# A change to a kernel

A Trainium2 kernel in raw Bass. Each change is traced through the code before it is run; then its result is given, and at the end why.

## The inputs

From the reference program:

~~~python
D_MODEL = 2048
BATCH = 1
SEQ = 256
DEPTH = 1
N_BRANCH = 4
MIX_W = D_MODEL // 4
POOL_GROUPS = 4
POOL_WINDOWS = (2, 4, 8, 16)
POOL_GC = MIX_W // POOL_GROUPS
POOL_OUT = D_MODEL // POOL_GROUPS
CONF_W = MIX_W
CONF_KERNEL = 31
SC_W = MIX_W
SC_KERNEL = 3
FN_GROUPS = 4
FN_GC = MIX_W // FN_GROUPS
OFF_A = 0
OFF_B = OFF_A + MIX_W
OFF_C = OFF_B + 2 * CONF_W
OFF_D = OFF_C + 3 * SC_W
OFF_G = OFF_D + MIX_W
N_IN = OFF_G + N_BRANCH * D_MODEL
N_GROUPS = 4
EXPERTS_PER_GROUP = 8
N_EXPERTS = N_GROUPS * EXPERTS_PER_GROUP
TOP_K = 2
D_EXPERT = D_MODEL // 4
EXPERT_BLOCK = 128
EPS = 1e-6
kernel_name = "hybrid_pool_conformer_shortconv_fnet_hmoe_adaln"
_drawn_inputs = setup_inputs
def setup_inputs(seed: int = 0) -> dict:
    key = jax.random.key(seed)
    ks = iter(jax.random.split(key, 32))
    L, D = DEPTH, D_MODEL
    def nrm(shape, scale):
        return jax.random.normal(next(ks), shape, jnp.float32) * scale
    return {
        "x": nrm((BATCH, SEQ, D), 1.0),
        "c": nrm((BATCH, D), 1.0),
        "ada_w": nrm((L, D, 6 * D), 0.5 * D ** -0.5),
        "ada_b": nrm((L, 6 * D), 0.01),
        "norm1_g": 1.0 + nrm((L, D), 0.02),
        "w_in": nrm((L, D, N_IN), D ** -0.5),
        "pool_w": nrm((L, POOL_GROUPS, POOL_GC, POOL_OUT), POOL_GC ** -0.5),
        "pool_scale": 1.0 + nrm((L, D), 0.02),
        "conf_dw_w": nrm((L, CONF_KERNEL, CONF_W), CONF_KERNEL ** -0.5),
        "conf_dw_b": nrm((L, CONF_W), 0.01),
        "conf_ln_g": 1.0 + nrm((L, CONF_W), 0.02),
        "conf_ln_b": nrm((L, CONF_W), 0.01),
        "conf_w_out": nrm((L, CONF_W, D), CONF_W ** -0.5),
        "sc_conv_w": nrm((L, SC_KERNEL, SC_W), SC_KERNEL ** -0.5),
        "sc_w_out": nrm((L, SC_W, D), SC_W ** -0.5),
        "fnet_w_out": nrm((L, MIX_W, D), MIX_W ** -0.5),
        "w_o": nrm((L, D, D), D ** -0.5),
        "norm2_g": 1.0 + nrm((L, D), 0.02),
        "rg_w": nrm((L, D, N_GROUPS), D ** -0.5),
        "rg_b": nrm((L, N_GROUPS), 0.01),
        "re_w": nrm((L, D, N_EXPERTS), D ** -0.5),
        "re_b": nrm((L, N_EXPERTS), 0.01),
        "exp_w1": nrm((L, N_EXPERTS, D, D_EXPERT), D ** -0.5),
        "exp_w3": nrm((L, N_EXPERTS, D, D_EXPERT), D ** -0.5),
        "exp_w2": nrm((L, N_EXPERTS, D_EXPERT, D), D_EXPERT ** -0.5),
        "final_g": 1.0 + nrm((D,), 0.02),
    }
def setup_inputs(seed=0):
    import zlib
    import numpy as np
    out = dict(_drawn_inputs(seed))
    spreads = {}
    factors = {'pool_scale': 16.62,
     'conf_dw_b': 8.0,
     'conf_ln_g': 21.099,
     'conf_ln_b': 34.809,
     'rg_b': 22.033,
     're_b': 30.777,
     'final_g': 7.459,
     'norm2_g': 4.314}
    for name, (base, spread) in spreads.items():
        noise = np.random.default_rng([zlib.crc32(name.encode()), seed]).standard_normal(out[name].shape)
        drawn = base * np.exp(spread * noise) if base else spread * noise
        out[name] = __import__('jax').numpy.asarray(drawn.astype(out[name].dtype))
    for name, factor in factors.items():
        out[name] = (out[name] * factor).astype(out[name].dtype)
    return out
~~~

## The kernel

This version passes the check below. Parts that the changes do not touch are left out, as marked.

~~~python
from contextlib import ExitStack
# ... lines 2 to 7 stand in the diff
AX_X = mybir.AxisListType.X
P = 128
D = 2048
S = 256
KT = D // P
TT = S // P
MIX = D // 4
MT = MIX // P
N_BRANCH = 4
GROUPS, PER_GROUP = 4, 8
NE = GROUPS * PER_GROUP
F = D // 4
FT = F // P
# ... lines 21 to 23 left out
OFF_A, OFF_B, OFF_C, OFF_D, OFF_G = 0, MIX, 3 * MIX, 6 * MIX, 7 * MIX
SLOT = 4096
N_SLOT = 7
W_SLOTS = 4
BW = 4
ADA_SLOTS = 2
# ... lines 30 to 44 stand in the diff
          exp_w2, final_g, keep_consts, mix_consts, iota_const, out):
    with ExitStack() as ctx:
        def sb(name, shape, dt=F32):
# ... lines 48 to 53 stand in the diff
        r_m = sb("r_m", [P, 4096 + 2048 + 2176 + 2048])
        r_c = sb("r_c", [P, N_MIXC])
        keep = sb("keep", [P, N_KEEP])
        col = sb("col", [P, N_COL])
        mod = sb("mod", [P, 6, KT])
        scale1 = sb("scale1", [P, KT])
        scale2 = sb("scale2", [P, KT])
        ccol = sb("ccol", [P, KT])
        stat = sb("stat", [P, 32])
        def slot(s):
            return ring[:, s, :]
        hT = r_h[:, :].rearrange("p (c t) -> p c t", c=KT)
        x1 = r_h[:, :].rearrange("p (t d) -> p t d", t=TT)
        brT = r_b[:, :].rearrange("p (b c t) -> p b c t", b=N_BRANCH, c=MT)
        xn2 = r_b[:, :].rearrange("p (t d) -> p t d", t=TT)
# ... lines 69 to 77 left out
        diag = r_m[:, 6144:6144 + 2048].rearrange("p (c k) -> p c k", c=KT)
        junk = r_m[:, 6144:6144 + 2048]
        acc = r_m[:, 8320:8320 + 2048]
        iota = r_m[:, 8320:8320 + 512]
        YS = r_m[:, 0:KT * PADDED].rearrange("p (c j) -> p c j", c=KT)
# ... lines 83 to 96 stand in the diff
        crow = ring[0:KT, 0, 384:512]
        lg = sb("lg", [P, TT, 36])
        lrow = sb("lrow", [1, 36])
        ra = sb("ra", [P, TT, 4, PER_GROUP])
        m1 = sb("m1", [P, TT, 4, PER_GROUP])
        m2 = sb("m2", [P, TT, 4, PER_GROUP])
        r8 = sb("r8", [P, TT, 5, PER_GROUP])
# ... lines 104 to 111 stand in the diff
        const_in = sem("const_in")
        mixc_in = sem("mixc_in")
        x_loaded = sem("x_loaded")
        ada_in = [sem(f"ada_in{i}") for i in range(ADA_FIRST)]
        ada2_in = [sem(f"ada2_in{i}") for i in range(ADA_SLOTS)]
# ... lines 117 to 128 left out
        y_done = sem("y_done")
# ... lines 130 to 149 left out
        x1_ready = sem("x1_ready")
        xn2_ready = sem("xn2_ready")
        h2_t = sem("h2_t")
# ... lines 153 to 156 left out
        mask_ready = sem("mask_ready")
        pos_done = sem("pos_done")
        cnt_ready = sem("cnt_ready")
        start_done = sem("start_done")
        table_ready = sem("table_ready")
# ... lines 162 to 179 stand in the diff
        comb_done = sem("comb_done")
        x2_ready = sem("x2_ready")
        sq_done = sem("sq_done")
        fin_ready = sem("fin_ready")
        fg_in = sem("fg_in")
        out_done = sem("out_done")
        acc_step = sem("acc_step")
# ... lines 187 to 192 left out
        out_v = out.rearrange("(t p) d -> p t d", p=P)
        e1_v = exp_w1.rearrange("e (k p) n -> e p k n", p=P)
        e3_v = exp_w3.rearrange("e (k p) n -> e p k n", p=P)
        e2_v = exp_w2.rearrange("e (k p) n -> e p k n", p=P)
# ... lines 197 to 208 left out
        def _(sp):
            def load_ada(v, k, s, done):
                sp.dma_start(slot(s).rearrange("p (k n) -> p k n", k=2),
                             ada_v[:, 2 * k:2 * k + 2, bass.ds(v * D, D)]).then_inc(done, 16)
# ... lines 213 to 216 left out
            sp.dma_start(x_in, x_v).then_inc(x_loaded, 16)
            for n in range(ADA0):
                if n >= ADA_FIRST:
                    sp.wait_ge(acc_step, 2 * (n - ADA_FIRST + 1))
                load_ada(n // 8, n % 8, 3 + n % ADA_FIRST, ada_in[n % ADA_FIRST])
            sp.wait_ge(cols_ready, 2)
            for q in range(G0):
                if q == 3:
                    sp.wait_ge(acc_step, 2 * (13))
                if q >= W_SLOTS:
                    sp.wait_ge(w_used, q - W_SLOTS + 1)
                load_w(q, q % 2, UNIT_COLS[q // 2])
            def gate_loads(g, i):
                for j in range(4):
                    if j == 0 and g is None:
                        sp.wait_ge(acc_step, 2 * (14))
                        sp.dma_start(slot(BW)[:, 0:2048].rearrange("p (q n) -> p q n", q=4),
                                     pool_w.rearrange("q c n -> c q n")).then_inc(bw_in, 16)
                    elif j % 2 == 0 and g is not None:
                        sp.wait_ge(y_done, 4 * g + j)
# ... lines 237 to 239 left out
                    for half in range(2):
                        q = 2 * j + half
                        sp.wait_ge(w_used, G0 + q - W_SLOTS + 1 + 8 * i)
                        load_w(G0 + q, half, OFF_G + j * MIX + i * D)
                    for k in (2 * j, 2 * j + 1):
                        sp.wait_ge(acc_step, 2 * (ADA0 + k - ADA_SLOTS + 1 + 8 * i))
# ... lines 246 to 249 left out
            for n in range(8):
                if n == 2:
                    sp.wait_ge(w_used, 2 * (UNITS))
                    sp.dma_start(x1, x_v).then_inc(x_again, 16)
                if n == 3:
                    sp.wait_ge(mod_ready, 6)
                    sp.dma_start(iota, iota_const).then_inc(iota_in, 16)
                    sp.dma_start(rw[:, :, 0:4], rg_w.rearrange("(k p) n -> p k n", p=P)).then_inc(iota_in, 16)
                    sp.dma_start(rw[:, :, 4:36], re_w.rearrange("(k p) n -> p k n", p=P)).then_inc(iota_in, 16)
# ... lines 259 to 295 stand in the diff
            pe.wait_ge(const_in, 16 * 13)
            nc.tensor.transpose(ps[:, 7, 0:128], prow[:, 0, :], ident)
            nc.tensor.transpose(ps[:, 7, 128:168], prow[0:40, 1, :], ident[0:40, 0:40])
            nc.tensor.transpose(ps[:, 7, 168:168 + CONF_K * MT], prow[0:CONF_K * MT, 2, :],
                                ident[0:CONF_K * MT, 0:CONF_K * MT])
            nc.tensor.transpose(ps[:, 7, 320:336], crow, ident[0:KT, 0:KT]).then_inc(cols_t, 1)
# ... lines 302 to 310 left out
            def sum_ada(n, bank):
                pe.wait_ge(acc_step, 16 * (n + 1))
# ... lines 313 to 409 left out
            with pe.Fori(1, N_BRANCH) as g:
                for j in range(4):
# ... lines 412 to 428 left out
                    last.then_inc(y_done, 1)
# ... lines 430 to 454 left out
            pe.wait_ge(x1_ready, 8)
            for t in range(TT):
                pe.wait_ge(xn2_ready, t + 1)
            for b in range(8):
# ... lines 459 to 462 left out
                last.then_inc(h2_t, 1)
# ... lines 464 to 472 left out
            mall = ra[:, :, :, :].rearrange("p t g e -> p t (g e)")
            mm(ps[:, 1, 0:32], tri, mall[:, 0, :], start=True, stop=True)
            mm(ps[:, 1, 32:64], ones, mall[:, 0, :], start=True, stop=False)
            mm(ps[:, 1, 32:64], tri, mall[:, 1, :], start=False, stop=True)
            mm(ps[0:32, 2, 0:P], mall[:, 0, :], ones, start=True, stop=False)
# ... lines 478 to 535 stand in the diff
                    pe.wait_ge(yT_savedV, 1)
                if i >= 2:
                    pe.wait_ge(yT_savedA, i - 1)
                    pe.wait_ge(yT_savedV, i)
                for k in range(KT):
# ... lines 541 to 556 left out
        def _(act):
            A = nc.scalar.activation
# ... lines 559 to 572 left out
            for dst, src in small:
                act.dma_start(dst, src).then_inc(const_in, 16)
# ... lines 575 to 579 left out
            A(stat[:, 2:4], stat[:, 2:4], ACT.Sqrt).then_inc(root_done, 1)
            act.wait_ge(root_done, 1)
            for t in range(TT):
                A(x_in[:, t, :], x_in[:, t, :], ACT.Copy, scale=stat[:, 2 + t:3 + t]).then_inc(xn_ready, 1)
            for b in range(8):
                act.wait_ge(xT_done, b + 1)
                A(r_h[:, b * 512:(b + 1) * 512], ps[:, b, :], ACT.Copy).then_inc(xT_saved, 1)
# ... lines 587 to 593 left out
            A(tmp[0], ps[:, 0:2, :], ACT.Sigmoid).then_inc(unit_saved, 1)
            act.wait_ge(w_used, 2 * (3))
            act.wait_ge(unit_saved, 2)
            A(tmp[0], ps[:, 0:2, :], ACT.Copy).then_inc(unit_saved, 1)
            act.wait_ge(conv_done, 2)
            act.wait_ge(sc_done, 1)
            A(pq[:, :, 0:S], brT[:, 1, :, :], ACT.Square).then_inc(ln_step, 1)
            act.wait_ge(inv_ready, 2)
            A(tmp[1][:, 0:S], tmp[1][:, 0:S], ACT.Sqrt).then_inc(root_done, 1)
# ... lines 603 to 608 left out
            A(tmp[0], ps[:, 4:6, :], ACT.Copy).then_inc(unit_saved, 1)
            act.wait_ge(w_used, 2 * (7))
            A(tmp[1], ps[:, 0:2, :], ACT.Copy).then_inc(unit_saved, 1)
            for q in range(4):
                act.wait_ge(dft_done, q + 1)
                act.wait_ge(ln_sum, 2)
                A(pq[:, q, :], ps[:, (2, 3, 6, 7)[q], :], ACT.Copy).then_inc(dft_saved, 1)
            act.wait_ge(pool_done, 1)
            A(r_b[:, 0:1024], ps[:, 0:2, :], ACT.Copy).then_inc(pool_ready, 1)
            def gate(done, n, y_before):
                act.wait_ge(w_used, 2 * (done))
                act.wait_ge(y_saved, y_before)
                A(tmp[n % 2], ps[:, u_bank(n):u_bank(n) + 2, :], ACT.Sigmoid).then_inc(unit_saved, 1)
            for j in range(4):
                gate(N_UNIT + j + 1, N_UNIT + j, max(j - 1, 0))
                if j == 0:
                    act.wait_ge(dft_done, 5)
                    A(r_b[:, 3072:4096], ps[:, 2:4, :], ACT.Copy).then_inc(dft_saved, 1)
# ... lines 627 to 631 left out
            A(gt1row, ps[:, 4:8, :], ACT.Copy).then_inc(row_saved, 1)
            for t in range(TT):
                act.wait_ge(x1_ready, 4 * t + 4)
                act.wait_ge(sq_done, 2 + t)
                A(junk, x1[:, t, :], ACT.Square, accum_out=stat[:, 4 + t:5 + t]).then_inc(sq_done, 1)
            for t in range(TT):
                r = stat[:, 6 + t:7 + t]
                act.wait_ge(inv_ready, 3 + t)
# ... lines 640 to 645 stand in the diff
                    A(h2T[:, k, :], tiles(b, 1)[:, k % 2, :], ACT.Identity, bias=mod[:, SH2, k:k + 1],
                      scale=scale2[:, k:k + 1]).then_inc(h2_ready, 1)
            act.wait_ge(r_ask, 1)
# ... lines 649 to 672 stand in the diff
                act.wait_ge(yT_done, i + 1)
                A(yn[:, i, 0:1024], ps[:, b:b + 2, :], ACT.Copy).then_inc(yT_savedA, 1)
            for t in range(TT):
                for n in range(4):
# ... lines 677 to 683 stand in the diff
        @block.vector
        def _(v):
            V = nc.vector
            steps = [0]
            def step(ins):
                steps[0] += 1
                ins.then_inc(chain_v, 1)
                v.wait_ge(chain_v, steps[0])
# ... lines 692 to 697 left out
            V.reciprocal(stat[:, 2:4], stat[:, 2:4]).then_inc(inv_ready, 1)
            def ada_chunk(s, k, first):
                w = slot(s).rearrange("p (k n) -> p k n", k=2)
                for i in range(2):
                    kk = 2 * k + i
# ... lines 703 to 708 left out
            for n in range(ADA0):
# ... lines 710 to 712 left out
                for i, ins in enumerate(ada_chunk(3 + n % ADA_FIRST, n % 8, n % 8 == 0)):
                    ins.then_inc(acc_step, 1)
                    v.wait_ge(acc_step, 2 * n + i + 1)
                if n % 8 == 7:
                    m = n // 8
                    v.wait_ge(summed, m + 1)
                    V.tensor_tensor(mod[:, m, :], ps[:, 2, 0:KT], col[:, C_ADA + m * KT:C_ADA + (m + 1) * KT],
                                    ALU.add).then_inc(mod_ready, 1)
            v.wait_ge(mod_ready, 2)
            V.scalar_tensor_tensor(out=scale1[:, :], in0=mod[:, SC1, :], scalar=1.0, in1=col[:, C_N1:C_N1 + KT],
                                   op0=ALU.add, op1=ALU.mult).then_inc(cols_ready, 1)
            V.memset(r_m[:, 6144:6144 + MT * (S + CONF_K - 1) + MT * (S + SC_K - 1)], 0.0).then_inc(cols_ready, 1)
# ... lines 725 to 728 left out
            v.sem_inc(unit_saved, 1)
# ... lines 730 to 767 left out
            V.tensor_tensor(brT[:, 1, :, :], brT[:, 1, :, :], mrow.unsqueeze(1).broadcast_to([P, MT, S]),
                            ALU.subtract).then_inc(conv_done, 1)
            v.wait_ge(w_used, 2 * (5))
            V.tensor_tensor(brT[:, 2, :, :], tiles(0), z, ALU.mult).then_inc(unit_saved, 1)
            v.wait_ge(ln_sum, 2)
            step(V.tensor_scalar(mrow, ps[:, y_bank(4), 0:S], 1.0 / MIX, EPS, ALU.mult, ALU.add))
            v.sem_inc(ln_step, 1)
            V.reciprocal(mrow, mrow).then_inc(inv_ready, 1)
            v.wait_ge(root_done, 2)
            V.tensor_tensor(brT[:, 1, :, :], brT[:, 1, :, :], mrow.unsqueeze(1).broadcast_to([P, MT, S]),
                            ALU.mult).then_inc(conv_done, 1)
            def ada_two(i, j):
                for k in (2 * j, 2 * j + 1):
# ... lines 781 to 783 left out
                    for a, ins in enumerate(ada_chunk(5 + k % 2, k, k == 0)):
                        ins.then_inc(acc_step, 1)
                        v.wait_ge(acc_step, 2 * ADA0 + 2 * k + a + 1 + 16 * i)
            for j in range(4):
                n = N_UNIT + j
                ada_two(0, j)
                v.wait_ge(y_done, j + 1)
# ... lines 791 to 796 left out
            with v.Fori(1, N_BRANCH) as g:
                v.wait_ge(summed, 2 + g)
                V.tensor_tensor(mod[:, bass.ds(g + 1, 1), :].rearrange("p a k -> p (a k)"), ps[:, y_bank(N_UNIT), 0:KT],
                                col[:, bass.ds(C_ADA + (g + 1) * KT, KT)], ALU.add).then_inc(mod_ready, 1)
                for j in range(4):
                    n = N_UNIT + j
                    ada_two(g, j)
                    v.wait_ge(y_done, 4 * g + j + 1)
                    v.wait_ge(unit_saved, n + 1 + 4 * g)
                    gy = tmp[n % 2]
                    V.tensor_tensor(gy, ps[:, y_bank(n):y_bank(n) + 2, :].rearrange("p b n -> p (b n)"), gy,
                                    ALU.mult).then_inc(merge_step, 1)
# ... lines 809 to 811 left out
                    V.tensor_tensor(m, m, gy, ALU.add).then_inc(y_saved, 1)
            v.wait_ge(mod_ready, 5)
            v.wait_ge(dft_done, 5)
            V.tensor_tensor(diag, ident.unsqueeze(1).broadcast_to([P, KT, P]),
                            mod[:, GT1, :].unsqueeze(2).broadcast_to([P, KT, P]), ALU.mult).then_inc(diag_ready, 1)
            v.wait_ge(summed, 6)
            V.tensor_tensor(mod[:, GT2, :], ps[:, 2, 0:KT], col[:, C_ADA + GT2 * KT:C_ADA + (GT2 + 1) * KT],
                            ALU.add).then_inc(mod_ready, 1)
            step(V.scalar_tensor_tensor(out=scale2[:, :], in0=mod[:, SC2, :], scalar=1.0, in1=col[:, C_N2:C_N2 + KT],
                                        op0=ALU.add, op1=ALU.mult))
            v.wait_ge(x_again, 16)
            v.wait_ge(row_saved, 1)
            for t in range(TT):
                for n in range(4):
# ... lines 826 to 833 stand in the diff
                V.reciprocal(stat[:, 6 + t:7 + t], stat[:, 6 + t:7 + t]).then_inc(inv_ready, 1)
            for b in range(1, 8, 2):
                v.wait_ge(h2_t, b + 1)
                for k in (2 * b, 2 * b + 1):
                    V.tensor_scalar(h2T[:, k, :], tiles(b, 1)[:, k % 2, :], scale2[:, k:k + 1], mod[:, SH2, k:k + 1],
                                    ALU.mult, ALU.add).then_inc(h2_ready, 1)
# ... lines 840 to 849 left out
            V.tensor_tensor(r8[:, :, 0, 0:4], lg[:, :, 0:4], b8(rs[:, 0, :], 4), ALU.subtract).then_inc(r_ask, 1)
# ... lines 851 to 870 left out
            v.sem_inc(r_ask, 1)
# ... lines 872 to 877 left out
            flat = "p t g e -> p (t g e)"
            V.tensor_tensor(ra[:, :, :, :].rearrange(flat), m1[:, :, :, :].rearrange(flat),
                            m2[:, :, :, :].rearrange(flat), ALU.add).then_inc(mask_ready, 1)
# ... lines 881 to 887 left out
            step(V.tensor_scalar(ct[:, 1, :], ct[:, 0, :], float(NWIN), 1.0, ALU.is_gt, ALU.add))
            for w in range(2, MAXWIN):
                ins = V.scalar_tensor_tensor(out=ct[:, 1, :], in0=ct[:, 0, :], scalar=float(w * NWIN), in1=ct[:, 1, :],
                                             op0=ALU.is_gt, op1=ALU.add)
                if w < MAXWIN - 1:
# ... lines 893 to 899 stand in the diff
            for m, r in ((m1, 13), (m2, 14)):
# ... lines 901 to 916 stand in the diff
                step(V.scalar_tensor_tensor(out=sel[:, t, 0:PAIRS], in0=iota, scalar=rs[:, 14, t:t + 1],
# ... lines 918 to 961 stand in the diff
                b = 4 * (i % 2) + 2
                v.wait_ge(yT_done, i + 1)
                V.tensor_copy(yn[:, i, 1024:2048], ps[:, b:b + 2, :].rearrange("p b n -> p (b n)")).then_inc(yT_savedV, 1)
# ... lines 965 to 972 stand in the diff
                r = stat[:, 16 + t:17 + t]
                step(V.tensor_reduce(r, stat[:, 8 + 4 * t:12 + 4 * t], AX_X, ALU.add))
                step(V.tensor_scalar(r, r, 1.0 / D, EPS, ALU.mult, ALU.add))
# ... lines 976 to 982 stand in the diff
    keep = np.zeros((P, N_KEEP), np.float32)
    keep[:, 0:128] = np.eye(P)
# ... lines 985 to 990 stand in the diff
        left = w // 2
        lo, hi = np.clip(t - left, 0, S), np.clip(t + w - left, 0, S)
        inside = (t[:, None] >= lo[None, :]) & (t[:, None] < hi[None, :])
        pool[:, q, :] = inside / (hi - lo)[None, :] - np.eye(S)
    a = 2 * np.pi * (np.outer(t, t) % S) / S
# ... lines 996 to 1029 left out
~~~

## The check

Each version is built for the chip and then run in the instruction-level simulator with its race detector on. The run must end, and the outputs must be finite and agree with the reference within bounds. A version can fail by a data race, a semaphore race, a deadlock, NaN or inf, wrong values, a read of memory that it has not written, or a refusal by the build. The simulator fills memory that was never written with NaN and refuses most reads of bytes that still belong to an earlier tile.

## Change 1, to the kernel above

~~~diff
--- before.py
+++ after.py
@@ -2,6 +2,8 @@
 import concourse.bass as bass
 from concourse import mybir
 F32 = mybir.dt.float32
+F32R = mybir.dt.float32r
+BF16 = mybir.dt.bfloat16
 I32 = mybir.dt.int32
 ALU = mybir.AluOpType
 ACT = mybir.ActivationFunctionType
@@ -30,15 +32,20 @@
 ADA_FIRST = 4
 NWIN = 64
 MAXWIN = S // NWIN
+PIECES = 16
+RING2 = 4
 PAIRS = S * 2
 PADDED = PAIRS + NWIN
+MAXPASS = NE + (PAIRS - 1) // (NWIN + 1)
+NPT = MAXPASS + 1
 C_N1, C_ADA, C_N2 = 0, 16, 112
 C_PS, C_DWB, C_LNG, C_LNB, C_SCW = 128, 144, 148, 152, 156
 C_DW = 168
 N_COL = C_DW + CONF_K * MT
 SH1, SC1, GT1, SH2, SC2, GT2 = range(6)
 K_ID, K_ONE, K_TRI, K_IO8 = 0, 128, 256, 384
-N_KEEP = 400
+K_II, K_IDX, K_PASS = 400, 464, 465
+N_KEEP = K_PASS + MAXPASS
 N_MIXC = 1024 * 3 + 256
 def build(nc, x, c, ada_w, ada_b, norm1_g, w_in, pool_w, pool_scale, conf_dw_w, conf_dw_b, conf_ln_g,
           conf_ln_b, branch_w, sc_conv_w, w_o, norm2_g, rg_w, rg_b, re_w, re_b, exp_w1, exp_w3,
@@ -48,6 +55,7 @@
             return ctx.enter_context(nc.sbuf_tensor(name, shape, dt))
         def sem(name):
             return ctx.enter_context(nc.semaphore(name))
+        base = (nc.sbuf_base + 31) // 32 * 32
         ring = sb("ring", [P, N_SLOT, SLOT])
         r_h = sb("r_h", [P, KT * S])
         r_b = sb("r_b", [P, KT * S])
@@ -83,14 +91,28 @@
         e0 = KT * PADDED
         rw = r_m[:, e0:e0 + KT * 36].rearrange("p (c n) -> p c n", c=KT)
         silu_sb = r_m[:, e0 + 576:e0 + 832]
-        hid = r_m[:, e0 + 832:e0 + 1088].rearrange("p (f n) -> p f n", f=FT)
         pool_c = r_c[:, 0:2048].rearrange("p (s q t) -> p s q t", s=TT, q=4)
         dftp = r_c[:, 2048:3072].rearrange("p (s n) -> p s n", s=TT)
         dftc = r_c[:, 3072:3328]
-        sel = r_c[:, 0:TT * PADDED].rearrange("p (t j) -> p t j", t=TT)
-        wT = r_c[:, 1152:2176].rearrange("p (i t) -> p i t", i=4)
-        xe = r_c[:, 2176:3200].rearrange("p (c n) -> p c n", c=KT)
-        sel_e = r_c[:, 3200:3328].rearrange("p (t n) -> p t n", t=TT)
+        def at(name, shape, dt, offset):
+            return nc.alloc_sbuf_tensor_at(name, shape, dt, offset=base + offset)
+        def chunk(s):
+            return ring[:, s // 2, (s % 2) * 2048:(s % 2 + 1) * 2048]
+        w_hi = at("w_hi", [P, 2, 1024], F32R, 65536)
+        w_lo = at("w_lo", [P, 2, 1024], F32R, 73728)
+        xe = at("xe", [P, KT, 2 * NWIN], F32R, 81920)
+        xparts = at("xparts", [P, 3, TT, D], BF16, 90112)
+        sel = r_c[:, 0:576].bitcast(BF16).rearrange("p (t j) -> p t j", t=TT)
+        sel_e = r_c[:, 576:640].bitcast(BF16).rearrange("p (t n) -> p t n", t=TT)
+        wT = r_c[:, 640:1664].rearrange("p (i t) -> p i t", i=4)
+        hid = r_c[:, 1664:2176].rearrange("p (f n) -> p f n", f=FT)
+        xs = r_c[:, 2176:3200].rearrange("p (c n) -> p c n", c=KT)
+        h_sb = [r_b[:, 0:512], r_b[:, 512:1024]]
+        selw = r_b[:, 1024:3072]
+        fgrow = r_b[:, 2048:4096]
+        squares = r_b[:, 0:2048]
+        remain = r_b
+        ii = keep[:, K_II:K_II + 64]
         ident, ones, tri = keep[:, 0:128], keep[:, 128:256], keep[:, 256:384]
         io8 = keep[:, 384:400].rearrange("p (t e) -> p t e", t=TT)
         prow = ring[:, 0, 0:384].rearrange("p (a b) -> p a b", a=3)
@@ -104,8 +126,11 @@
         rs = sb("rs", [P, 16, TT])
         ct = sb("ct", [32, 2, P])
         st = sb("st", [P, 3, NE])
-        tab = sb("tab", [1, 4, NE], I32)
-        wtab = sb("wtab", [1, (MAXWIN - 1) * NE], I32)
+        etab = sb("etab", [1, NPT], I32)
+        otab = sb("otab", [1, NPT + 1], I32)
+        ntab = sb("ntab", [1, 1], I32)
+        ec = sb("ec", [32, 16])
+        eh = sb("eh", [32, 3, MAXPASS])
         ps = ctx.enter_context(nc.psum_tensor("ps", [P, 8, 512], F32))
         def tiles(b, n=2):
             return ps[:, b:b + n, :].rearrange("p b (h t) -> p (b h) t", t=S)
@@ -162,18 +187,30 @@
         selw_ready = sem("selw_ready")
         selw_t = sem("selw_t")
         wT_ready = sem("wT_ready")
-        exp_in = [sem(f"exp_in{i}") for i in range(6)]
-        exp_free = [sem(f"exp_free{i}") for i in range(6)]
+        w13_in = [sem(f"w13_in{i}") for i in range(RING2)]
+        w2_in = [sem(f"w2_in{i}") for i in range(RING2)]
+        hi_done = sem("hi_done")
+        lo_done = sem("lo_done")
+        piece_used = sem("piece_used")
+        w2_used = sem("w2_used")
         sel_ready = sem("sel_ready")
         gathered = sem("gathered")
-        xe_mul = sem("xe_mul")
+        xe_step = sem("xe_step")
+        xs_ready = sem("xs_ready")
+        xhi_done = sem("xhi_done")
         xe_ready = sem("xe_ready")
-        h1_done = sem("h1_done")
-        h3_done = sem("h3_done")
+        h1_saved = sem("h1_saved")
+        h3_saved = sem("h3_saved")
+        t1_done = sem("t1_done")
+        t3_done = sem("t3_done")
         silu_done = sem("silu_done")
         hid_ready = sem("hid_ready")
-        ye_done = sem("ye_done")
         ye_saved = sem("ye_saved")
+        parts_sub = sem("parts_sub")
+        parts_act = sem("parts_act")
+        col_done = sem("col_done")
+        pass_hot = sem("pass_hot")
+        pass_done = sem("pass_done")
         yT_done = sem("yT_done")
         yT_savedA = sem("yT_savedA")
         yT_savedV = sem("yT_savedV")
@@ -259,37 +296,56 @@
                 sp.wait_ge(w_used, WO0 + n - W_SLOTS + 1)
                 sp.dma_start(slot((WO0 + n) % W_SLOTS).rearrange("p (k n) -> p k n", k=2),
                              wo_v[:, 2 * n:2 * n + 2, :]).then_inc(w_in_sem[(WO0 + n) % W_SLOTS], 16)
-            def load_expert(e, s):
-                if s < 4:
-                    src = (e1_v, e3_v)[s // 2][bass.ds(e, 1), :, 8 * (s % 2):8 * (s % 2) + 8, :]
-                    dst = slot(s).rearrange("p (k n) -> p k n", k=8)
-                else:
-                    src = e2_v[bass.ds(e, 1), :, 2 * (s - 4):2 * (s - 4) + 2, :]
-                    dst = slot(s).rearrange("p (k n) -> p k n", k=2)
-                sp.dma_start(dst, src.rearrange("e p k n -> (e p) k n")).then_inc(exp_in[s], 16)
-            for s in (4, 5, 2, 3, 0, 1):
-                if s == 4:
-                    sp.wait_ge(y_done, 16)
-                elif s == 5:
-                    sp.wait_ge(acc_step, 2 * (6 * 8))
-                elif s == 1:
+            def load_w13(e, c, p):
+                src = (e1_v, e3_v)[c // 4][bass.ds(e, 1), :, 4 * (c % 4):4 * (c % 4) + 4, :]
+                sp.dma_start(chunk(c % 4).rearrange("p (k n) -> p k n", k=4), src.rearrange("e p k n -> (e p) k n")
+                             ).then_inc(w13_in[c % 4], 16)
+            def load_w2(e, j):
+                src = e2_v[bass.ds(e, 1), :, j, :]
+                sp.dma_start(chunk(4 + j), src.rearrange("e p n -> (e p) n")).then_inc(w2_in[j], 16)
+            for s in (2, 3, 0, 1):
+                if s == 1:
                     sp.wait_ge(wo_done, 8)
                 else:
                     sp.wait_ge(w_used, WO0 + 5 + (s - 2) % 4)
-                load_expert(0, s)
-            with sp.Fori(1, NE) as e:
-                for s in range(6):
-                    sp.wait_ge(exp_free[s], e)
-                    load_expert(e, s)
-            sp.dma_start(slot(6)[:, 0:D], final_g.rearrange("(o d) -> o d", o=1).broadcast_to([P, D])
-                         ).then_inc(fg_in, 16)
+                for h in range(2):
+                    if s < 2:
+                        load_w13(0, 2 * s + h, 0)
+                    else:
+                        load_w2(0, 2 * (s - 2) + h)
+            sp.wait_ge(table_ready, 1)
+            n_pass = sp.value_load(ntab[0:1, 0:1], min_val=NE, max_val=MAXPASS)
+            with sp.Fori(0, MAXPASS) as p:
+                with sp.If(p < n_pass):
+                    e = sp.value_load(etab[0:1, bass.ds(p, 1)], min_val=0, max_val=NE - 1)
+                    with sp.If(p > 0):
+                        for c in range(4):
+                            sp.wait_ge(lo_done, 16 * p + 2 * c + 2)
+                            load_w13(e, c, p)
+                    for c in range(4, 8):
+                        sp.wait_ge(lo_done, 16 * p + 2 * c + 2)
+                        load_w13(e, c, p)
+                    with sp.If(p > 0):
+                        for j in range(4):
+                            sp.wait_ge(w2_used, 4 * p + j + 1)
+                            load_w2(e, j)
+            sp.wait_ge(selw_t, 1)
+            sp.dma_start(fgrow, final_g.rearrange("(o d) -> o d", o=1).broadcast_to([P, D])).then_inc(fg_in, 16)
             for t in range(TT):
                 sp.wait_ge(fin_ready, t + 1)
-                sp.dma_start(out_v[:, t, :], slot(2 + t // 2)[:, (t % 2) * D:(t % 2 + 1) * D]).then_inc(out_done, 16)
+                sp.dma_start(out_v[:, t, :], slot(2)[:, t * D:(t + 1) * D]).then_inc(out_done, 16)
             sp.wait_ge(out_done, 32)
         @block.gpsimd
         def _(pool):
             pool.dma_start(r_c[:, :], mix_consts).then_inc(mixc_in, 16)
+            flat = "p t d -> p (t d)"
+            for i in range(2):
+                pool.wait_ge(parts_act, i + 1)
+                dst = remain[:, :] if i == 0 else xparts[:, 2, :, :].rearrange(flat)
+                if i == 0:
+                    pool.wait_ge(h2_t, 8)
+                nc.gpsimd.tensor_tensor(dst, r_b[:, :], xparts[:, i, :, :].rearrange(flat),
+                                        ALU.subtract).then_inc(parts_sub, 1)
         @block.tensor
         def _(pe):
             mm = nc.tensor.matmul
@@ -478,58 +534,63 @@
             mm(ps[0:32, 2, 0:P], mall[:, 1, :], ones, start=False, stop=True).then_inc(pos_done, 1)
             pe.wait_ge(cnt_ready, 1)
             mm(ps[:, 3, 0:32], ct[:, 0, :], tri[0:32, 0:32], start=True, stop=True)
-            mm(ps[:, 3, 32:64], ct[:, 1, :], tri[0:32, 0:32], start=True, stop=True)
-            mm(ps[:, 3, 64:96], ct[:, 1, :], ident[0:32, 0:32], start=True, stop=True).then_inc(start_done, 1)
+            mm(ps[0:32, 3, 32:33], tri[0:32, 0:32], ct[:, 0, 0:1], start=True, stop=True)
+            mm(ps[0:32, 3, 33:34], tri[0:32, 0:32], ct[:, 1, 0:1], start=True, stop=True).then_inc(start_done, 1)
+            pe.wait_ge(pass_hot, 1)
+            mm(ps[0:1, 2, 0:MAXPASS], keep[0:32, K_IDX:K_IDX + 1], eh[:, 0, :], start=True, stop=True)
+            mm(ps[0:1, 2, 64:64 + MAXPASS], ones[0:32, 0:1], eh[:, 1, :], start=True, stop=True)
+            mm(ps[0:1, 2, 128:129], ones[0:32, 0:1], ct[:, 1, 0:1], start=True, stop=True).then_inc(pass_done, 1)
+            gat = ps[:, 0:2, :].rearrange("p b (c n) -> p (b c) n", n=NWIN)
+            ye = ps[:, 4:8, :].rearrange("p b (c n) -> p (b c) n", n=P)
+            def gather():
+                for k in range(KT):
+                    for t in range(TT):
+                        for i in range(3):
+                            last = mm(gat[:, k, :], xparts[:, i, t, k * P:(k + 1) * P], sel_e[:, t, :],
+                                      start=(t == 0 and i == 0), stop=(t == TT - 1 and i == 2))
+                last.then_inc(gathered, 1)
+            def turn(m):
+                pe.wait_ge((h1_saved, h3_saved)[m], p + 1)
+                for f in range(FT):
+                    last = mm(ps[:, 2 + m, f * NWIN:(f + 1) * NWIN], h_sb[m][:, f * P:(f + 1) * P], ii,
+                              start=True, stop=True)
+                last.then_inc((t1_done, t3_done)[m], 1)
+            pe.sem_inc(piece_used, 2)
+            pe.sem_inc(w2_used, 4)
+            pe.wait_ge(sel_ready, 1)
+            pe.wait_ge(parts_sub, 2)
+            gather()
             pe.wait_ge(selw_ready, 1)
             for i in range(4):
                 for t in range(TT):
                     last = nc.tensor.transpose(tiles(4)[:, i, t * P:(t + 1) * P],
-                                               slot(6)[:, t * PAIRS + i * P:t * PAIRS + (i + 1) * P], ident)
+                                               selw[:, t * PAIRS + i * P:t * PAIRS + (i + 1) * P], ident)
             last.then_inc(selw_t, 1)
             pe.wait_ge(wT_ready, 1)
-            gat = ps[:, 0:2, :].rearrange("p b (c n) -> p (b c) n", n=NWIN)
-            ye = ps[:, 4:6, :].rearrange("p b (c n) -> p (b c) n", n=NWIN)
-            def expert_pass(e, p, free):
-                pe.wait_ge(sel_ready, p + 1)
-                for k in range(KT):
-                    for t in range(TT):
-                        last = mm(gat[:, k, :], xn2[:, t, k * P:(k + 1) * P], sel_e[:, t, :],
-                                  start=(t == 0), stop=(t == TT - 1))
-                last.then_inc(gathered, 1)
-                pe.wait_ge(xe_ready, p + 1)
-                for s in range(4):
-                    pe.wait_ge(exp_in[s], 16 * e + 16)
-                    w = slot(s).rearrange("p (k n) -> p k n", k=8)
-                    for kk in range(8):
-                        k = 8 * (s % 2) + kk
-                        for f in range(FT):
-                            last = mm(ps[:, 2 + s // 2, f * NWIN:(f + 1) * NWIN], w[:, kk, f * P:(f + 1) * P],
-                                      xe[:, k, :], start=(k == 0 and f == 0), stop=(k == KT - 1),
-                                      skip_group_check=True)
-                    if s % 2:
-                        last.then_inc((h1_done, h3_done)[s // 2], 1)
-                    elif free:
-                        last.then_inc(exp_free[s], 1)
-                pe.wait_ge(hid_ready, p + 1)
-                for s in (4, 5):
-                    pe.wait_ge(exp_in[s], 16 * e + 16)
-                    w = slot(s).rearrange("p (k n) -> p k n", k=2)
-                    for kk in range(2):
-                        k = 2 * (s - 4) + kk
+            n_pass = pe.value_load(ntab[0:1, 0:1], min_val=NE, max_val=MAXPASS)
+            with pe.Fori(0, MAXPASS) as p:
+                with pe.If(p < n_pass):
+                    pe.wait_ge(xe_ready, p + 1)
+                    for i in range(PIECES):
+                        pe.wait_ge(lo_done, 16 * p + i + 1 + 8)
+                        for kk in range(2):
+                            k = 2 * (i % 8) + kk
+                            for part in (w_hi, w_lo):
+                                last = mm(ps[:, 2 + i // 8, :], xe[:, k, :], part[:, i % 2, kk * F:(kk + 1) * F],
+                                          start=(k == 0 and part is w_hi), stop=(k == KT - 1 and part is w_lo))
+                        last.then_inc(piece_used, 1)
+                        if i == 11:
+                            turn(0)
+                    pe.wait_ge(sel_ready, p + 2)
+                    gather()
+                    turn(1)
+                    pe.wait_ge(hid_ready, p + 1)
+                    for j in range(4):
+                        pe.wait_ge(w2_in[j], 16 * p + 16)
                         for m in range(KT):
-                            last = mm(ye[:, m, :], w[:, kk, m * P:(m + 1) * P], hid[:, k, :],
-                                      start=(k == 0 and m % 8 == 0), stop=(k == FT - 1), skip_group_check=True)
-                    if s == 4 and free:
-                        last.then_inc(exp_free[s], 1)
-                last.then_inc(ye_done, 1)
-            pe.wait_ge(table_ready, 1)
-            with pe.Fori(0, NE) as e:
-                base = pe.value_load(tab[0:1, 2, bass.ds(e, 1)], min_val=0, max_val=48)
-                more = pe.value_load(tab[0:1, 3, bass.ds(e, 1)], min_val=0, max_val=MAXWIN - 1)
-                with pe.Fori(0, MAXWIN - 1) as w:
-                    with pe.If(more > w):
-                        expert_pass(e, base + w, False)
-                expert_pass(e, base + more, True)
+                            last = mm(ye[:, m, :], chunk(4 + j)[:, m * P:(m + 1) * P], hid[:, j, :],
+                                      start=(j == 0 and m % 4 == 0), stop=(j == FT - 1), skip_group_check=True)
+                        last.then_inc(w2_used, 1)
             for i in range(4):
                 b = 4 * (i % 2)
                 if i == 0:
@@ -640,6 +701,9 @@
                 A(r, r, ACT.Sqrt).then_inc(root_done, 1)
                 act.wait_ge(root_done, 3 + t)
                 A(xn2[:, t, :], x1[:, t, :], ACT.Copy, scale=stat[:, 6 + t:7 + t]).then_inc(xn2_ready, 1)
+            act.wait_ge(xn2_ready, 2)
+            act.wait_ge(x1_ready, 8)
+            A(xparts[:, 0, :, :], xn2, ACT.Copy).then_inc(parts_act, 1)
             for b in range(0, 8, 2):
                 act.wait_ge(h2_t, b + 1)
                 for k in (2 * b, 2 * b + 1):
@@ -649,24 +713,34 @@
             A(r8[:, :, 1, 0:4], r8[:, :, 0, 0:4], ACT.Exp).then_inc(r_exp, 1)
             act.wait_ge(r_ask, 2)
             A(rs[:, 8, :], rs[:, 7, :], ACT.Exp).then_inc(r_exp, 1)
+            act.wait_ge(parts_sub, 1)
+            A(xparts[:, 1, :, :].rearrange("p t d -> p (t d)"), remain[:, :], ACT.Copy).then_inc(parts_act, 1)
+            act.wait_ge(table_ready, 1)
+            A(sel_e, sel[:, :, 0:NWIN], ACT.Copy).then_inc(sel_ready, 1)
+            act.wait_ge(xs_ready, 1)
+            A(xe[:, :, 0:NWIN], xs, ACT.Copy).then_inc(xhi_done, 1)
             act.wait_ge(selw_t, 1)
             A(wT[:, :, :], tiles(4), ACT.Copy).then_inc(wT_ready, 1)
-            def expert_pass(p, off, free):
-                A(sel_e[:, :, :], sel[:, :, bass.ds(off, NWIN)], ACT.Copy).then_inc(sel_ready, 1)
-                act.wait_ge(h1_done, p + 1)
-                if free:
-                    act.sem_inc(exp_free[1], 1)
-                A(silu_sb, ps[:, 2, 0:FT * NWIN], ACT.Silu).then_inc(silu_done, 1)
-            act.wait_ge(table_ready, 1)
-            with act.Fori(0, NE) as e:
-                last_off = act.value_load(tab[0:1, 1, bass.ds(e, 1)], min_val=0, max_val=PAIRS)
-                base = act.value_load(tab[0:1, 2, bass.ds(e, 1)], min_val=0, max_val=48)
-                more = act.value_load(tab[0:1, 3, bass.ds(e, 1)], min_val=0, max_val=MAXWIN - 1)
-                with act.Fori(0, MAXWIN - 1) as w:
-                    with act.If(more > w):
-                        off = act.value_load(wtab[0:1, bass.ds(w * NE + e, 1)], min_val=0, max_val=PAIRS)
-                        expert_pass(base + w, off, False)
-                expert_pass(base + more, last_off, True)
+            n_pass = act.value_load(ntab[0:1, 0:1], min_val=NE, max_val=MAXPASS)
+            with act.Fori(0, MAXPASS) as p:
+                with act.If(p < n_pass):
+                    off = act.value_load(otab[0:1, bass.ds(p + 2, 1)], min_val=0, max_val=PAIRS)
+                    act.wait_ge(gathered, p + 1)
+                    A(sel_e, sel[:, :, bass.ds(off, NWIN)], ACT.Copy).then_inc(sel_ready, 1)
+                    for i in range(PIECES):
+                        if i == 10:
+                            act.wait_ge(piece_used, 16 * p + 8 + 2)
+                            A(h_sb[0], ps[:, 2, :], ACT.Copy).then_inc(h1_saved, 1)
+                        if i == 14:
+                            act.wait_ge(t1_done, p + 1)
+                            A(silu_sb, ps[:, 2, 0:FT * NWIN], ACT.Silu).then_inc(silu_done, 1)
+                        if i % 2 == 0:
+                            act.wait_ge(w13_in[i // 2 % 4], 32 * p + 16 * (i // 8) + 16)
+                        act.wait_ge(piece_used, 16 * p + i + 1)
+                        A(w_hi[:, i % 2, :], chunk(i // 2 % 4)[:, (i % 2) * 1024:(i % 2 + 1) * 1024], ACT.Copy
+                          ).then_inc(hi_done, 1)
+                    act.wait_ge(xs_ready, p + 2)
+                    A(xe[:, :, 0:NWIN], xs, ACT.Copy).then_inc(xhi_done, 1)
             yn = ring[:, 0:2, :].rearrange("p s (i d) -> p (s i) d", d=D)
             for i in range(4):
                 b = 4 * (i % 2)
@@ -677,7 +751,7 @@
                     act.wait_ge(x2_ready, 4 * t + n + 1)
                     if t:
                         act.wait_ge(sq_done, 4 + n + 1)
-                    A(slot(4)[:, n * MIX:(n + 1) * MIX], x1[:, t, n * MIX:(n + 1) * MIX], ACT.Square,
+                    A(squares[:, n * MIX:(n + 1) * MIX], x1[:, t, n * MIX:(n + 1) * MIX], ACT.Square,
                       accum_out=stat[:, 8 + 4 * t + n:9 + 4 * t + n]).then_inc(sq_done, 1)
                 act.wait_ge(inv_ready, 5 + t)
                 A(stat[:, 16 + t:17 + t], stat[:, 16 + t:17 + t], ACT.Sqrt).then_inc(root_done, 1)
@@ -826,8 +900,8 @@
                     v.wait_ge(wo_done, 4 * t + n + 1)
                     prod = slot(6)[:, (n % 2) * MIX:(n % 2 + 1) * MIX]
                     step(V.tensor_tensor(prod, ps[:, 4 * t + n, :], gt1row[:, n * MIX:(n + 1) * MIX], ALU.mult))
-                    xs = x1[:, t, n * MIX:(n + 1) * MIX]
-                    V.tensor_tensor(xs, xs, prod, ALU.add).then_inc(x1_ready, 1)
+                    x1n = x1[:, t, n * MIX:(n + 1) * MIX]
+                    V.tensor_tensor(x1n, x1n, prod, ALU.add).then_inc(x1_ready, 1)
             for t in range(TT):
                 v.wait_ge(sq_done, 3 + t)
                 step(V.tensor_scalar(stat[:, 6 + t:7 + t], stat[:, 4 + t:5 + t], 1.0 / D, EPS, ALU.mult, ALU.add))
@@ -893,7 +967,23 @@
                     step(ins)
             ins.then_inc(cnt_ready, 1)
             v.wait_ge(start_done, 1)
-            step(V.tensor_copy(st[:, :, :], ps[:, 3, 0:96].rearrange("p (a e) -> p a e", a=3)))
+            v.wait_ge(cnt_ready, 1)
+            step(V.tensor_copy(st[:, 0, :], ps[:, 3, 0:32]))
+            step(V.tensor_copy(ec[:, 0:2], ps[0:32, 3, 32:34]))
+            passes = keep[0:32, K_PASS:K_PASS + MAXPASS]
+            for w in range(MAXWIN):
+                step(V.tensor_scalar(ec[:, 2:3], ec[:, 1:2], float(w), None, ALU.add))
+                step(V.tensor_scalar(ec[:, 3:4], ct[:, 1, 0:1], float(w), None, ALU.is_gt))
+                step(V.tensor_scalar(ec[:, 4:5], ec[:, 0:1], float(w * NWIN), None, ALU.add))
+                hot = eh[:, 2, :] if w else eh[:, 0, :]
+                step(V.tensor_scalar(hot, passes, ec[:, 2:3], ec[:, 3:4], ALU.is_equal, ALU.mult))
+                if w == 0:
+                    step(V.tensor_scalar(eh[:, 1, :], hot, ec[:, 4:5], None, ALU.mult))
+                else:
+                    step(V.scalar_tensor_tensor(out=eh[:, 1, :], in0=hot, scalar=ec[:, 4:5], in1=eh[:, 1, :],
+                                                op0=ALU.mult, op1=ALU.add))
+                    step(V.tensor_tensor(eh[:, 0, :], eh[:, 0, :], hot, ALU.add))
+            v.sem_inc(pass_hot, 1)
             mall = ra[:, :, :, :].rearrange("p t g e -> p t (g e)")
             for t in range(TT):
                 step(V.tensor_tensor(mall[:, t, :], ps[:, 1, t * 32:(t + 1) * 32], st[:, 0, :], ALU.add))
@@ -901,16 +991,12 @@
                 mm_ = m[:, :, :, :].rearrange("p t g e -> p t (g e)")
                 step(V.tensor_tensor(mm_, mm_, mall, ALU.mult))
                 step(V.tensor_reduce(rs[:, r, :], mm_, AX_X, ALU.add))
-            trow = lg[0:1, 0, 0:32]
-            for w in range(MAXWIN - 1):
-                step(V.tensor_scalar(wtab[0:1, w * NE:(w + 1) * NE], st[0:1, 0, :], float(w * NWIN), float(PAIRS),
-                                     ALU.add, ALU.min))
-            step(V.tensor_copy(tab[0:1, 2, :], st[0:1, 1, :]))
-            step(V.tensor_scalar(st[0:1, 2, :], st[0:1, 2, :], -1.0, None, ALU.add))
-            step(V.tensor_copy(tab[0:1, 3, :], st[0:1, 2, :]))
-            step(V.scalar_tensor_tensor(out=trow, in0=st[0:1, 2, :], scalar=float(NWIN), in1=st[0:1, 0, :],
-                                        op0=ALU.mult, op1=ALU.add))
-            step(V.tensor_copy(tab[0:1, 1, :], trow))
+            step(V.memset(otab[:, :], 0))
+            step(V.memset(etab[:, :], 0))
+            v.wait_ge(pass_done, 1)
+            step(V.tensor_copy(etab[0:1, 0:MAXPASS], ps[0:1, 2, 0:MAXPASS]))
+            step(V.tensor_copy(otab[0:1, 1:1 + MAXPASS], ps[0:1, 2, 64:64 + MAXPASS]))
+            step(V.tensor_copy(ntab[:, :], ps[0:1, 2, 128:129]))
             v.wait_ge(iota_in, 48)
             for t in range(TT):
                 step(V.tensor_scalar(sel[:, t, 0:PAIRS], iota, rs[:, 13, t:t + 1], None, ALU.is_equal))
@@ -918,44 +1004,57 @@
                                             in1=sel[:, t, 0:PAIRS], op0=ALU.is_equal, op1=ALU.add))
             step(V.memset(sel[:, :, PAIRS:PADDED], 0.0))
             v.sem_inc(table_ready, 1)
-            for t in range(TT):
-                sw = slot(6)[:, t * PAIRS:(t + 1) * PAIRS]
-                sw2 = slot(6)[:, (2 + t) * PAIRS:(3 + t) * PAIRS]
+            v.wait_ge(parts_act, 2)
+            v.wait_ge(parts_sub, 2)
+            for t in range(TT):
+                sw = selw[:, t * PAIRS:(t + 1) * PAIRS]
+                sw2 = selw[:, (2 + t) * PAIRS:(3 + t) * PAIRS]
                 step(V.tensor_scalar(sw, iota, rs[:, 13, t:t + 1], rs[:, 11, t:t + 1], ALU.is_equal, ALU.mult))
                 step(V.tensor_scalar(sw2, iota, rs[:, 14, t:t + 1], rs[:, 12, t:t + 1], ALU.is_equal, ALU.mult))
                 step(V.tensor_tensor(sw, sw, sw2, ALU.add))
             v.sem_inc(selw_ready, 1)
             gat = ps[:, 0:2, :].rearrange("p b (c n) -> p (b c) n", n=NWIN)
-            ye = ps[:, 4:6, :].rearrange("p b (c n) -> p (b c) n", n=NWIN)
+            ye = ps[:, 4:8, :].rearrange("p b (c n) -> p (b c) n", n=P)[:, :, 0:NWIN]
             def wide(ap):
                 return ap.unsqueeze(2).broadcast_to([P, KT, NWIN])
-            def expert_pass(p, off, free):
-                v.wait_ge(gathered, p + 1)
-                V.tensor_tensor(xe, gat, wide(scale2[:, :]), ALU.mult).then_inc(xe_mul, 1)
-                v.wait_ge(xe_mul, p + 1)
-                V.tensor_tensor(xe, xe, wide(mod[:, SH2, :]), ALU.add).then_inc(xe_ready, 1)
-                v.wait_ge(silu_done, p + 1)
-                v.wait_ge(h3_done, p + 1)
-                if free:
-                    v.sem_inc(exp_free[3], 1)
-                V.tensor_tensor(hid.rearrange("p f n -> p (f n)"), silu_sb, ps[:, 3, 0:FT * NWIN],
-                                ALU.mult).then_inc(hid_ready, 1)
-                v.wait_ge(ye_done, p + 1)
-                if free:
-                    v.sem_inc(exp_free[5], 1)
+            def tokens(n):
+                v.wait_ge(gathered, n)
+                V.tensor_tensor(xs, gat, wide(scale2[:, :]), ALU.mult).then_inc(xe_step, 1)
+                v.wait_ge(xe_step, n)
+                V.tensor_tensor(xs, xs, wide(mod[:, SH2, :]), ALU.add).then_inc(xs_ready, 1)
+                v.wait_ge(xhi_done, n)
+                V.tensor_tensor(xe[:, :, NWIN:2 * NWIN], xs, xe[:, :, 0:NWIN].bitcast(F32), ALU.subtract
+                                ).then_inc(xe_ready, 1)
+            def save_output(off):
                 V.tensor_tensor(YS[:, :, bass.ds(off, NWIN)], ye, wide(mod[:, GT2, :]), ALU.mult).then_inc(ye_saved, 1)
             v.wait_ge(h2_ready, 16)
-            with v.Fori(0, NE) as e:
-                last_off = v.value_load(tab[0:1, 1, bass.ds(e, 1)], min_val=0, max_val=PAIRS)
-                base = v.value_load(tab[0:1, 2, bass.ds(e, 1)], min_val=0, max_val=48)
-                more = v.value_load(tab[0:1, 3, bass.ds(e, 1)], min_val=0, max_val=MAXWIN - 1)
-                with v.Fori(0, MAXWIN - 1) as w:
-                    with v.If(more > w):
-                        off = v.value_load(wtab[0:1, bass.ds(w * NE + e, 1)], min_val=0, max_val=PAIRS)
-                        expert_pass(base + w, off, False)
-                expert_pass(base + more, last_off, True)
-                v.wait_ge(ye_saved, base + more + 1)
-            step(V.memset(stat[:, 25:26], 0.0))
+            step(V.memset(hid, 0.0))
+            v.sem_inc(lo_done, 8)
+            tokens(1)
+            n_pass = v.value_load(ntab[0:1, 0:1], min_val=NE, max_val=MAXPASS)
+            with v.Fori(0, MAXPASS) as p:
+                with v.If(p < n_pass):
+                    for i in range(PIECES):
+                        if i == 2:
+                            with v.If(p > 0):
+                                off = v.value_load(otab[0:1, bass.ds(p, 1)], min_val=0, max_val=PAIRS)
+                                v.wait_ge(w2_used, 4 * p + 4)
+                                save_output(off)
+                        v.wait_ge(hi_done, 16 * p + i + 1)
+                        V.tensor_tensor(w_lo[:, i % 2, :], chunk(i // 2 % 4)[:, (i % 2) * 1024:(i % 2 + 1) * 1024],
+                                        w_hi[:, i % 2, :].bitcast(F32), ALU.subtract).then_inc(lo_done, 1)
+                    v.wait_ge(piece_used, 16 * p + 16 + 2)
+                    V.tensor_copy(h_sb[1], ps[:, 3, :]).then_inc(h3_saved, 1)
+                    v.wait_ge(silu_done, p + 1)
+                    v.wait_ge(t3_done, p + 1)
+                    V.tensor_tensor(hid[:, :, 0:NWIN], silu_sb.rearrange("p (f n) -> p f n", f=FT),
+                                    ps[:, 3, 0:FT * NWIN].rearrange("p (f n) -> p f n", f=FT), ALU.mult
+                                    ).then_inc(hid_ready, 1)
+                    tokens(p + 2)
+            last_off = v.value_load(otab[0:1, bass.ds(n_pass, 1)], min_val=0, max_val=PAIRS)
+            v.wait_ge(w2_used, 4 * n_pass + 4)
+            save_output(last_off)
+            v.wait_ge(ye_saved, n_pass)
             v.sem_inc(yT_savedV, 1)
             yn = ring[:, 0:2, :].rearrange("p s (i d) -> p (s i) d", d=D)
             for i in range(4):
@@ -965,8 +1064,8 @@
             for t in range(TT):
                 for n in range(4):
                     v.wait_ge(comb_done, 4 * t + n + 1)
-                    xs = x1[:, t, n * MIX:(n + 1) * MIX]
-                    V.tensor_tensor(xs, xs, ps[:, 4 * t + n, :], ALU.add).then_inc(x2_ready, 1)
+                    x1n = x1[:, t, n * MIX:(n + 1) * MIX]
+                    V.tensor_tensor(x1n, x1n, ps[:, 4 * t + n, :], ALU.add).then_inc(x2_ready, 1)
             v.wait_ge(fg_in, 16)
             for t in range(TT):
                 v.wait_ge(sq_done, 4 + 4 * (t + 1))
@@ -976,7 +1075,7 @@
                 V.reciprocal(r, r).then_inc(inv_ready, 1)
                 v.wait_ge(root_done, 5 + t)
                 V.scalar_tensor_tensor(out=slot(2)[:, t * D:(t + 1) * D], in0=x1[:, t, :], scalar=r,
-                                       in1=slot(6)[:, 0:D], op0=ALU.mult, op1=ALU.mult).then_inc(fin_ready, 1)
+                                       in1=fgrow, op0=ALU.mult, op1=ALU.mult).then_inc(fin_ready, 1)
 def constants():
     import numpy as np
     i = np.arange(P)
@@ -985,6 +1084,9 @@
     keep[:, 128:256] = 1.0
     keep[:, 256:384] = i[:, None] < i[None, :]
     keep[:, 384:400] = np.tile(np.arange(8), 2)
+    keep[:, K_II:K_II + 64] = i[:, None] % 64 == np.arange(64)
+    keep[:, K_IDX] = i
+    keep[:, K_PASS:] = np.arange(MAXPASS)
     t = np.arange(S)
     pool = np.zeros((S, 4, S))
     for q, w in enumerate(POOL_WINDOWS):
~~~

### Trace

1. The hunks in order.
- Constants: F32R, BF16, PIECES=16, RING2=4, MAXPASS=32+511//65=39, NPT=40, N_KEEP=465+39=504.
- Views: `chunk`; `w_hi`, `w_lo`, `xe`, `xparts` placed over ring slots 4 to 6; `sel`, `sel_e`, `wT`, `hid`, `xs` in r_c; `h_sb`, `selw`, `fgrow`, `squares`, `remain` in r_b.
- Tables: `tab`/`wtab` out; `etab`, `otab`, `ntab`, `ec`, `eh` in.
- Semaphores: exp_in/exp_free/h1_done/h3_done/ye_done replaced by per-piece counters.
- SP: half-slot loads, loop over passes; final_g into r_b.
- Pool: two subtractions making bf16 parts.
- PE: count matmuls, bf16 gather, F32R pieces in banks 2/3, turns, ye in banks 4-7.
- ACT, DVE: hi copies, lo subtractions, tables, tokens, output save, renamed `x1n`.
- Constants: `keep` columns.

2. Addresses. The ring is 7*16384=114688 bytes. w_hi is 65536..73728, w_lo to 81920 (slot 4); xe is 16*128*4=8192, to 90112; xparts is 3*2*2048*2=24576, to exactly 114688. No mutual overlap, and chunks 0..7 stay in slots 0..3. In r_c: sel 576 floats = 1152 bf16 = 2*576; sel_e 64 floats = 2*64 bf16; wT 640..1664; hid 1664..2176; xs 2176..3200, under 3328. silu_sb ends at 9216+832=10048 of 10368.

3. Space. The visible tensors: ring 114688, r_h and r_b 32768, r_m 41472, r_c 13312, keep 2016, col 1168, mod 384, three columns 192, stat 128, lg 288, lrow 144, ra/m1/m2 768, r8 320, rs 128, ct 1024, st 384, and the new tables 160+164+4+64+468. The sum is 210044 bytes, against about 212992 usable (224 KiB less 16 KiB, per the Trainium skill's SBUF page). The tables and keep grow by only about 380 bytes before padding. It fits as far as the printed allocations show.

4. Old occupants of slots 4 to 6. Are the removed waits `sp.wait_ge(y_done, 16)` and the acc_step wait needed? They guarded DMA into slots 4 and 5, which no longer happens. ACT writes xparts 0 after `act.wait_ge(x1_ready, 8)`; DVE issued its ada reads and gt1row/prod reads before that increment. Slot 4 is first written after gather 1, far behind the branch matmuls on PE. Closed.

5. Splitting xn2. ACT writes part 0, parts_act=1. Pool also waits `h2_t, 8`, so the PE transposes no longer read r_b, then subtracts in place. ACT waits parts_sub 1 and writes part 1; Pool waits parts_act 2 and writes part 2. That wait also follows completion of the first Pool instruction, so the cross-core warning on consecutive Pool instructions is met. No PSUM operand appears on Pool. DVE waits parts_act 2 and parts_sub 2 before writing selw over r_b. PE waits parts_sub 2 before gathering.

6. Pass table. `tri` is i<j, so ec[:,0] is the exclusive start and ec[:,1] the exclusive pass number. For w=0..3, hot selects pass first+w where nwin>w, with offset start+64w. The index matmul yields the expert, the ones matmul the offset, and the last matmul n_pass. Is 39 enough? Three extra passes cost 193 pairs, two cost 129, one costs 65; eight extras need at least 193+193+129=515 > 512. Seven is the maximum. eh[:,0], eh[:,1] and eh[:,2] are written before use; `pass_hot` follows a step. The last count instruction is not a step, but the added `cnt_ready` wait covers it.

7. otab indexing. Pass q stands at q+1. ACT reads p+2, at most 40 with 41 entries; entry 40 is 0 by memset. DVE reads p for pass p-1, and finally n_pass. Offsets are at most 512, and 512+64=576 fits sel and YS. Overlapping windows are saved in ascending pass order, so junk tails are overwritten. Between two saves DVE waits on later instructions of its own strict FIFO (`xe_step`), which orders the writes.

8. Piece ring. Start: piece_used=2, lo_done=8. Pass 0, i=0: ACT needs piece_used 1 and w13_in[0]=16; hi_done 1; lo_done 9; PE waits 9. i=2: needs piece_used 3, which is piece 0 finished. Pass 5, i=0: needs 81; start 2 + 64 + 15 = 81, piece 14 of pass 4, same parity. Pass 38, i=15: needs 624 = 2+608+14, piece 13 done. w_lo is protected through hi_done.

9. Chunk reloads. First half for pass p waits lo_done 16p+2c+2; at p=1, c=0 it is 18 = 8 + pieces 0..9, which include the readers of chunk 0. Second half at p=0, c=4 waits 10 = 8+2. Each in-flight load on one w13_in semaphore is consumed before the next is issued, since lo follows hi, which waited for it. ACT expects 32p+16 and 32p+32. No mixed DMA counts. w2: load j in pass 1 waits 5+j = 4+j+1. Closed.

10. Can the i==10/i==14 waits lock? ACT i=10 waits 16p+10 = pieces 0..7 used, saves bank 2. PE after piece 11 waits h1_saved, already issued, then turns. ACT i=13 needs piece 11, i=14 waits t1_done. No cycle. PE then needs sel_ready p+2, issued at ACT's pass start; gather and turn(1) need only h3_saved, which DVE gives after 16p+18. DVE i==2 in pass p waits w2_used 4p+4, finished PE work of pass p-1, whose hid_ready was already given. Closed.

11. PSUM. Banks 0/1: the next gather follows `xe_ready, p+1`, after DVE read gat. Bank 2: silu read precedes hid_ready, which PE awaits before the next pass. Bank 3: turn(1) waits h3_saved, and the next writer waits hid_ready. Banks 4-7: DVE's save at i==2 precedes its hid_ready p+1. ye tiles are 128 columns, four per bank, start only at m%4==0: one clearing per bank at j=0, as the Trainium skill's PSUM page requires. The initial transposes in banks 4/5 are read before wT_ready.

12. xe, xs, hid, sel_e. xe is rewritten only after gathered p+2, which follows pass p's pieces on PE. xs is rewritten after xhi_done of the previous pass. sel_e is rewritten after gathered p+1. hid is rewritten after t3_done p+1, behind the prior ye matmuls. Columns 64:128 of hid are zeroed, and ye's save takes 0:64. h_sb at r_b[0:1024] misses selw at 1024:3072.

13. Values. xe carries hi and lo in 128 rows; each meets w_hi and w_lo, and `ii` (i%64==j) sums rows r and r+64 while turning the result. All four products are present. Three bf16 parts recover the fp32 gather. F32R operands are paired with F32R, bf16 with bf16, F32 with F32; moving width is at most 512.

14. Startup order. V gives pass_hot, PE pass_done, V table_ready, ACT sel_ready 1, PE gather 1, V selw_ready then tokens(1), ACT xhi_done, PE selw_t, ACT wT_ready. PE needs selw_ready only after its gather, and V's parts waits are met by earlier ACT/Pool work. Acyclic.

15. Tail. DVE waits w2_used 4*n_pass+4, saves, waits ye_saved n_pass = (n_pass-1)+1, and raises yT_savedV to 1. fgrow loads after selw_t, so the overlap at 2048:3072 is free; squares uses 0:2048, disjoint from it. Slots 0..3 have no outstanding load after the last pass. The `xs` local on DVE was renamed, so the shared view stays bound.

16. Weighing. No fault was met. The riskiest access is the reuse of w_hi/w_lo, closed by `act.wait_ge(piece_used, 16 * p + i + 1)`; remaining risk is builder acceptance of the F32R views and the lines left out. The forecast is a pass.

Verdict before the run: it passes the check (chance of passing: 80 in 100).

### Result

The version passed the check.

## Why change 1 passed

A near version deadlocked:

~~~text
DeadlockException: Deadlock detected!
simulate(): machine quiescent with 10 timeline(s) still parked — deadlock:
  Core 0: DVE waits for PE, PE waits for ACT, ACT waits for DVE.
  The program has branches, so an instruction said to be still to come may never run.
  Core 0: DVE is stuck at I-3731 (TensorTensor, kernel.py:1021): gathered (Sem173) is 0 and must be >= 1. PE I-2094 (Matmult, kernel.py:556) would add 1, but comes 97 instructions after I-1996, where PE is stuck; 1 more instruction would add to it.
[cut]
~~~

From that version to this one (the hunks that bear on the fault; 5 others are left out):

~~~diff
--- before.py
+++ after.py
@@ -541,11 +541,4 @@
             mm(ps[0:1, 2, 64:64 + MAXPASS], ones[0:32, 0:1], eh[:, 1, :], start=True, stop=True)
             mm(ps[0:1, 2, 128:129], ones[0:32, 0:1], ct[:, 1, 0:1], start=True, stop=True).then_inc(pass_done, 1)
-            pe.wait_ge(selw_ready, 1)
-            for i in range(4):
-                for t in range(TT):
-                    last = nc.tensor.transpose(tiles(4)[:, i, t * P:(t + 1) * P],
-                                               selw[:, t * PAIRS + i * P:t * PAIRS + (i + 1) * P], ident)
-            last.then_inc(selw_t, 1)
-            pe.wait_ge(wT_ready, 1)
             gat = ps[:, 0:2, :].rearrange("p b (c n) -> p (b c) n", n=NWIN)
             ye = ps[:, 4:8, :].rearrange("p b (c n) -> p (b c) n", n=P)
@@ -564,7 +557,15 @@
                 last.then_inc((t1_done, t3_done)[m], 1)
             pe.sem_inc(piece_used, 2)
+            pe.sem_inc(w2_used, 4)
             pe.wait_ge(sel_ready, 1)
             pe.wait_ge(parts_sub, 2)
             gather()
+            pe.wait_ge(selw_ready, 1)
+            for i in range(4):
+                for t in range(TT):
+                    last = nc.tensor.transpose(tiles(4)[:, i, t * P:(t + 1) * P],
+                                               selw[:, t * PAIRS + i * P:t * PAIRS + (i + 1) * P], ident)
+            last.then_inc(selw_t, 1)
+            pe.wait_ge(wT_ready, 1)
             n_pass = pe.value_load(ntab[0:1, 0:1], min_val=NE, max_val=MAXPASS)
             with pe.Fori(0, MAXPASS) as p:
~~~

The place most likely to break is the start-up order around the first gather. ACT issues `act.wait_ge(xs_ready, 1)` and the xe copy before `act.wait_ge(selw_t, 1)` and the wT copy that raises `wT_ready`. DVE first raises `xs_ready` in `tokens(1)`, after `v.wait_ge(gathered, n)`. PE must therefore gather before it waits for wT. The passing version does so: `gather()` stands before `pe.wait_ge(selw_ready, 1)`, the transposes and `pe.wait_ge(wT_ready, 1)`.

The near version had the transposes and the `wT_ready` wait first. PE then waited for ACT's wT copy, ACT for `xs_ready`, and DVE for `gathered` to reach 1. That is the printed cycle "DVE waits for PE, PE waits for ACT, ACT waits for DVE". The message names `gathered` at 0 with DVE stuck. The part printed here does not name the waits of PE and ACT; by the order of the lines they are `wT_ready` and `xs_ready`. The gather has 16*2*3 = 96 matmuls, which fits an incrementing Matmult 97 instructions after PE's stop.

The deciding rule comes from the code: each engine meets its waits in program order, so the order must hold no cycle. The +8 and +4 bases shift waits and counters together and leave this cycle alone.

The trace in hindsight. The forecast was right. Step 14 decided it: it follows pass_done, table_ready, sel_ready, gather 1, tokens(1), xhi_done, selw_t and wT_ready, and finds no cycle. Step 16 ranked the w_hi/w_lo reuse as riskiest, while the near version's fault lay in the start-up order that step 14 had closed.

The counts hold on recounting: 210044 bytes, 39 passes, 81 and 624 for `piece_used`, 18 and 10 for `lo_done`.

The result settles, for the simulator, the doubt of step 16 about builder acceptance of the F32R views and about the lines left out. Step 4 leaned on left-out lines for the place of gt1row and the old users of slots 4 to 6. Chip behaviour is not run.

To carry over. When a hand-synchronised kernel gains a first gather beside an older transpose and copy handshake, list the start-up waits of each engine in program order and check that no engine awaits a result whose producer first needs this engine's later work.
